# A change to a kernel

A Trainium2 kernel in Tile. Each change is traced through the code before it is run; then its result is given, and at the end why.

## The inputs

From the reference program:

~~~python
D_MODEL = 1024
BATCH = 1
SEQ = 1024
DEPTH = 1
FOX_HEADS = 8
FOX_HEAD_DIM = 64
FOX_WIDTH = FOX_HEADS * FOX_HEAD_DIM
RET_HEADS = 4
RET_HEAD_DIM = 128
RET_WIDTH = RET_HEADS * RET_HEAD_DIM
MIX_WIDTH = FOX_WIDTH + RET_WIDTH
D_FF = 4 * D_MODEL
Q_BLOCK = 128
RET_CHUNK = 128
ROPE_BASE = 10000.0
EPS = 1e-6
N_MOD = 6
IN_COLS = 4 * FOX_WIDTH + FOX_HEADS + 4 * RET_WIDTH
kernel_name = "hybrid_fox_retention_adaln_block"
_drawn_inputs = setup_inputs
def setup_inputs(seed: int = 0) -> dict:
    key = jax.random.key(seed)
    ks = jax.random.split(key, 16)
    nrm = jax.random.normal
    f32 = jnp.float32
    return {
        "x": nrm(ks[0], (BATCH, SEQ, D_MODEL), f32),
        "c": nrm(ks[1], (BATCH, D_MODEL), f32),
        "w_ada": nrm(ks[2], (DEPTH, D_MODEL, N_MOD * D_MODEL), f32) * (0.5 * D_MODEL ** -0.5),
        "b_ada": nrm(ks[3], (DEPTH, N_MOD * D_MODEL), f32) * 0.02,
        "w_in": nrm(ks[4], (DEPTH, D_MODEL, IN_COLS), f32) * D_MODEL ** -0.5,
        "b_forget": 2.0 + 0.5 * nrm(ks[5], (DEPTH, FOX_HEADS), f32),
        "q_norm_gain": 1.0 + 0.05 * nrm(ks[6], (DEPTH, FOX_HEAD_DIM), f32),
        "k_norm_gain": 1.0 + 0.05 * nrm(ks[7], (DEPTH, FOX_HEAD_DIM), f32),
        "fox_out_gain": 1.0 + 0.05 * nrm(ks[8], (DEPTH, FOX_HEADS, FOX_HEAD_DIM), f32),
        "ret_out_gain": 1.0 + 0.05 * nrm(ks[9], (DEPTH, RET_HEADS, RET_HEAD_DIM), f32),
        "w_out": nrm(ks[10], (DEPTH, MIX_WIDTH, D_MODEL), f32) * MIX_WIDTH ** -0.5,
        "w_mlp_in": nrm(ks[11], (DEPTH, D_MODEL, D_FF), f32) * D_MODEL ** -0.5,
        "w_mlp_out": nrm(ks[12], (DEPTH, D_FF, D_MODEL), f32) * D_FF ** -0.5,
    }
def setup_inputs(seed=0):
    import zlib
    import numpy as np
    out = dict(_drawn_inputs(seed))
    spreads = {}
    factors = {'b_forget': 2.821,
     'q_norm_gain': 8.0,
     'k_norm_gain': 8.0,
     'fox_out_gain': 8.0,
     'ret_out_gain': 8.0}
    for name, (base, spread) in spreads.items():
        noise = np.random.default_rng([zlib.crc32(name.encode()), seed]).standard_normal(out[name].shape)
        drawn = base * np.exp(spread * noise) if base else spread * noise
        out[name] = __import__('jax').numpy.asarray(drawn.astype(out[name].dtype))
    for name, factor in factors.items():
        out[name] = (out[name] * factor).astype(out[name].dtype)
    return out
~~~

## The kernel

This version passes the check below.

~~~python
import math
from contextlib import ExitStack
import numpy as np
import concourse.bass as bass
import concourse.tile as tile
from concourse import mybir
from concourse.masks import make_identity, make_upper_triangular
from concourse._compat import with_exitstack
F32 = mybir.dt.float32
F32R = mybir.dt.float32r
AF = mybir.ActivationFunctionType
ALU = mybir.AluOpType
AX = mybir.AxisListType
PSUM = bass.MemoryType.PSUM
DRAM = bass.MemoryType.DRAM
P = 128
S = 1024
D = 1024
NT = S // P
NK = D // P
FH, FD = 8, 64
RH, RD = 4, 128
FW = FH * FD
RW = RH * RD
DFF = 4 * D
EPS = 1e-6
OFF_FL = 4 * FW
OFF_R = OFF_FL + FH
CH = 512
NEG = -3.0e38
GAMMA = [1.0 - 2.0 ** (-5.0 - h) for h in range(RH)]
def _log1p_coefs(deg=10):
    k = np.arange(200)
    node = 0.5 + 0.5 * np.cos(np.pi * (k + 0.5) / 200)
    p = np.polynomial.chebyshev.Chebyshev.fit(node, np.log1p(node) / node, deg, domain=[0, 1])
    return [float(v) for v in p.convert(kind=np.polynomial.Polynomial).coef]
@with_exitstack
def tile_block(
    ctx: ExitStack,
    tc: tile.TileContext,
    x: bass.AP,
    c: bass.AP,
    w_ada: bass.AP,
    b_ada: bass.AP,
    w_in: bass.AP,
    b_forget: bass.AP,
    q_gain: bass.AP,
    k_gain: bass.AP,
    fox_gain: bass.AP,
    ret_gain: bass.AP,
    w_out: bass.AP,
    w_up: bass.AP,
    w_down: bass.AP,
    rope: bass.AP,
    rconst: bass.AP,
    out: bass.AP,
):
    nc = tc.nc
    V, A, G, T, Q = nc.vector, nc.scalar, nc.gpsimd, nc.tensor, nc.sync
    cp = ctx.enter_context(tc.tile_pool(name="cp", bufs=1))
    wp = ctx.enter_context(tc.tile_pool(name="wp", bufs=1))
    dp = ctx.enter_context(tc.tile_pool(name="dp", bufs=1, space=DRAM))
    def tagged(tag, bufs):
        def make(shape, name, dt=F32):
            return wp.tile(shape, dt, tag=tag, name=name, bufs=bufs)
        return make
    s8 = tagged("s8", 18)
    mr = tagged("mr", 2)
    f4 = tagged("f4", 5)
    raw = tagged("raw", 2)
    ra = tagged("ra", 1)
    t2 = tagged("t2", 3)
    r2 = tagged("r2", 4)
    def f32(ap):
        return ap.bitcast(F32)
    ident = cp.tile([P, P], F32, name="ident")
    make_identity(nc, ident)
    tri = cp.tile([P, P], F32, name="tri")
    G.memset(tri, 1.0)
    G.affine_select(out=tri, in_=tri, compare_op=ALU.is_ge, fill=0.0, base=0, pattern=[[1, P]], channel_multiplier=-1)
    sm = cp.tile([P, 210], F32, name="sm")
    used = [0]
    def cols(n):
        used[0] += n
        return sm[:, used[0] - n : used[0]]
    ones, mhalf, e_base, qkg, kgc, bfc = (cols(1) for _ in range(6))
    r_x, c_sb, c_act = cols(8), cols(8), cols(8)
    rc = cols(12)
    bT = cols(48)
    mcol = cols(48)
    st_a, st_b = [cols(8) for _ in range(2)], [cols(4) for _ in range(2)]
    V.memset(ones, 1.0)
    V.memset(mhalf, -0.5)
    V.memset(e_base, math.e)
    def mod(m, k):
        return mcol[:, 8 * m + k : 8 * m + k + 1]
    rows_d = dp.tile([4, D], F32, name="rows_d")
    z_d = dp.tile([FH, S], F32, name="z_d")
    lf_d = dp.tile([FH, S], F32, name="lf_d")
    nc_d = dp.tile([FH, S], F32, name="nc_d")
    gf_d = dp.tile([S, FW], F32, name="gf_d")
    mixr_d = dp.tile([NT // 2, P, 4 * CH], F32, name="mixr_d")
    def rsqrt_(ap, n):
        G.tensor_tensor(ap, ap, mhalf.to_broadcast([P, n]), op=ALU.pow)
    def split_w(raw_ap, h_ap, l_ap, eng=V):
        A.copy(h_ap, raw_ap)
        eng.tensor_tensor(l_ap, raw_ap, f32(h_ap), op=ALU.subtract)
    px = ctx.enter_context(tc.tile_pool(name="px", bufs=1, space=PSUM))
    p1 = ExitStack()
    pr_ = p1.enter_context(tc.tile_pool(name="pr", bufs=3, space=PSUM))
    pb = p1.enter_context(tc.tile_pool(name="pb", bufs=4, space=PSUM))
    def xbank(name):
        return px.tile([P, CH], F32, tag="x", name=name)
    def bank(name):
        return pb.tile([P, CH], F32, tag="b", name=name)
    def rbank(name):
        return pr_.tile([P, CH], F32, tag="r", name=name)
    wada_v = w_ada.rearrange("(p j) e -> p j e", j=8)
    x_v = x.rearrange("(g i p) d -> g p i d", i=2, p=P)
    win_v = w_in.rearrange("(k p) e -> p k e", p=P)
    Q.dma_start(c_sb, c.rearrange("(p j) -> p j", j=8))
    ada_m = {}
    def load_ada_m(k):
        ada_m[k] = s8([P, 8, 2, P], f"wam{k}")
        for m in range(2):
            Q.dma_start(ada_m[k][:, :, m, :], wada_v[:, :, m * D + k * P : m * D + (k + 1) * P])
    early = []
    bsb = t2([48, P], "bsb")
    Q.dma_start(bsb, b_ada.rearrange("(a p) -> a p", p=P))
    load_ada_m(0)
    xg = []
    for g in range(4):
        xg.append(s8([P, 2, D], f"x{g}"))
        for i in range(2):
            Q.dma_start(xg[g][:, i, :], x_v[g][:, i, :])
        if g == 1:
            wr = raw([P, 2, CH], "wr_first")
            Q.dma_start(wr, win_v[:, 0:2, OFF_R + 3 * RW : OFF_R + 4 * RW])
            early.append(wr)
            load_ada_m(1)
        if g == 2:
            load_ada_m(2)
    A.activation(c_act, c_sb, AF.Sigmoid)
    V.tensor_tensor(c_act, c_act, c_sb, op=ALU.mult)
    bps = xbank("bps")
    T.transpose(bps[:, :48], bsb, ident[:48, :48])
    V.tensor_copy(bT, bps[:, :48])
    for m in (1, 4):
        V.tensor_scalar(bT[:, 8 * m : 8 * m + 8], bT[:, 8 * m : 8 * m + 8], 1.0, None, op0=ALU.add)
    def ada_sum(w, n=8):
        for j in range(2):
            V.tensor_scalar(w[:, j], w[:, j], c_act[:, j : j + 1], None, op0=ALU.mult)
        for j in range(2, n):
            a = w[:, j % 2]
            V.scalar_tensor_tensor(a, w[:, j], c_act[:, j : j + 1], a, op0=ALU.mult, op1=ALU.add)
    def ada_cols(w, ms, k, n=8):
        ps = xbank(f"mps{ms[0]}_{k}")
        rows = [(0, ones), (1, ones)] + [(j, c_act[:, j : j + 1]) for j in range(n, 8)]
        for i, m in enumerate(ms):
            for r, (j, rhs) in enumerate(rows):
                T.matmul(ps[:, i : i + 1], w[:, j, i, :], rhs, start=(r == 0), stop=(r == len(rows) - 1))
        for i, m in enumerate(ms):
            V.tensor_tensor(mod(m, k), ps[:, i : i + 1], bT[:, 8 * m + k : 8 * m + k + 1], op=ALU.add)
    def ada_piece(m, k):
        w = ra([P, 8, 1, P], f"wa{m}_{k}")
        Q.dma_start(w[:, :, 0, :], wada_v[:, :, m * D + k * P : m * D + (k + 1) * P])
        ada_sum(w)
        ada_cols(w, [m], k)
    def norm_x(t):
        xt = xg[t // 2][:, t % 2, :]
        rr = r_x[:, t : t + 1]
        for n in range(2):
            sq = r2([P, CH], f"xsq{t}{n}")
            A.activation(sq, xt[:, n * CH : (n + 1) * CH], AF.Square, accum_out=st_a[n][:, t : t + 1])
        V.tensor_tensor(rr, st_a[0][:, t : t + 1], st_a[1][:, t : t + 1], op=ALU.add)
        V.tensor_scalar(rr, rr, 1.0 / D, EPS, op0=ALU.mult, op1=ALU.add)
        rsqrt_(rr, 1)
        V.tensor_scalar(xt, xt, rr, None, op0=ALU.mult)
    hT = {}
    def make_hT(k, t0, n):
        if k not in hT:
            hT[k] = s8([P, 2, S], f"hT{k}", F32R)
        ht = hT[k]
        tp = rbank(f"tp{k}_{t0}")[:, : n * P]
        for i in range(n):
            t = t0 + i
            T.transpose(tp[:, i * P : (i + 1) * P], xg[t // 2][:, t % 2, k * P : (k + 1) * P], ident)
        h32 = t2([P, CH], f"h32_{k}_{t0}")[:, : n * P]
        A.activation(h32, tp, AF.Identity, bias=mod(0, k), scale=mod(1, k))
        hs = slice(t0 * P, (t0 + n) * P)
        V.tensor_copy(ht[:, 0, hs], h32)
        G.tensor_tensor(ht[:, 1, hs], h32, f32(ht[:, 0, hs]), op=ALU.subtract)
    def load_win(k, col, name):
        wr = raw([P, 2, CH], f"wr_{name}_{k}")
        Q.dma_start(wr, win_v[:, k : k + 2, col : col + CH])
        return wr
    def proj_group(name, col, half, evac, hook=None, toks=None, leng=V):
        toks = toks or range(4 * half, 4 * half + 4)
        ps, wr = {}, None
        for k in range(NK):
            if hook:
                hook(k)
            if k % 2 == 0:
                wr = early.pop(0) if early else load_win(k, col, f"{name}{half}")
            ws = f4([P, 2, CH], f"ws_{name}{half}_{k}", F32R)
            split_w(wr[:, k % 2, :], ws[:, 0, :], ws[:, 1, :], leng)
            for n, t in enumerate(toks):
                if k == 0:
                    ps[t] = (bank if n < 4 else rbank)(f"pp_{name}_{t}")
                hh = hT[k][:, 0, t * P : (t + 1) * P]
                hl = hT[k][:, 1, t * P : (t + 1) * P]
                T.matmul(ps[t], hh, ws[:, 0, :], start=(k == 0), stop=False)
                T.matmul(ps[t], hh, ws[:, 1, :], start=False, stop=False)
                T.matmul(ps[t], hl, ws[:, 0, :], start=False, stop=(k == NK - 1))
        for t in toks:
            evac(t, ps[t])
    def proj_block(name, col, evac, hook=None):
        for half in range(2):
            proj_group(name, col, half, evac, hook)
    def copy_out(t, dst, src):
        if t % 2 == 0:
            A.copy(dst, src)
        else:
            V.tensor_copy(dst, src)
    nat = {}
    def nat_tile(name, t):
        if (name, t // 4) not in nat:
            nat[name, t // 4] = s8([P, 4, CH], f"{name}{t // 4}")
        return nat[name, t // 4][:, t % 4, :]
    fox = {}
    def fox_tile(name, n):
        if (name, n) not in fox:
            fox[name, n] = s8([P, 2, NT, P], f"{name}{n}")
        return fox[name, n]
    def fox_pair_of(name, pr):
        return fox[name, pr // 2][:, pr % 2]
    def evac_fox(name):
        def go(t, ps):
            if name != "fv":
                sq = t2([P, CH], f"sq_{name}{t}")
                A.activation(sq, ps, AF.Square)
            for n in range(2):
                d = fox_tile(name, n)[:, :, t, :]
                (A.copy if n == 0 else V.tensor_copy)(d, ps[:, n * 256 : (n + 1) * 256].rearrange("p (a d) -> p a d", d=P))
            if name == "fv":
                return
            st = st_a[t % 2]
            V.tensor_reduce(st, sq.rearrange("p (h d) -> p h d", d=FD), axis=AX.X, op=ALU.add)
            V.tensor_scalar(st, st, 1.0 / FD, EPS, op0=ALU.mult, op1=ALU.add)
            rsqrt_(st, FH)
            for n in range(2):
                d = fox_tile(name, n)[:, :, t, :].rearrange("p a (h d) -> p a h d", d=FD)
                r = st[:, 4 * n : 4 * n + 4].rearrange("p (a h) -> p a h", h=2).unsqueeze(3).to_broadcast([P, 2, 2, FD])
                G.tensor_tensor(d, d, r, op=ALU.mult)
        return go
    tabs = {}
    def evac_rope(name):
        def go(t, ps):
            d = nat_tile(name, t)
            if name == "rk":
                V.tensor_tensor(
                    d.rearrange("p (h d) -> p h d", d=RD),
                    ps.rearrange("p (h d) -> p h d", d=RD),
                    rc[:, 0:4].unsqueeze(2).to_broadcast([P, RH, RD]),
                    op=ALU.mult,
                )
            else:
                copy_out(t, d, ps)
            dv = d.rearrange("p (a d) -> p a d", d=64)
            ac = r2([P, 2 * RH, 64], f"ac_{name}{t}")
            as_ = r2([P, 2 * RH, 64], f"as_{name}{t}")
            cs = tabs["cs"]
            G.tensor_tensor(ac, dv, cs[:, t, 0:64].unsqueeze(1).to_broadcast([P, 2 * RH, 64]), op=ALU.mult)
            G.tensor_tensor(as_, dv, cs[:, t, 64:128].unsqueeze(1).to_broadcast([P, 2 * RH, 64]), op=ALU.mult)
            V.tensor_tensor(dv[:, 0::2, :], ac[:, 0::2, :], as_[:, 1::2, :], op=ALU.subtract)
            V.tensor_tensor(dv[:, 1::2, :], as_[:, 0::2, :], ac[:, 1::2, :], op=ALU.add)
        return go
    def load_gain(g):
        t = f4([P, CH], f"gain_{g.tensor.name}")
        Q.dma_start(t, g.partition_broadcast(P))
        return t
    def evac_rg(t, ps):
        d = nat_tile("gr", t)
        A.activation(d, ps, AF.Sigmoid)
        V.tensor_tensor(d, ps, d, op=ALU.mult)
        G.tensor_tensor(d, d, tabs["ret"], op=ALU.mult)
    def evac_og(t, ps):
        sg = t2([P, CH], f"sgf{t}")
        A.activation(sg, ps, AF.Sigmoid)
        G.tensor_tensor(sg, sg, tabs["fox"], op=ALU.mult)
        Q.dma_start(gf_d[t * P : (t + 1) * P, :], sg)
    def forget_logits():
        wfr = t2([P, NK, 40], "wfr")
        V.memset(wfr, 0.0)
        for o in (0, 32):
            Q.dma_start(wfr[:, :, o : o + FH], win_v[:, :, OFF_FL : OFF_FL + FH])
        wf = t2([P, NK, 40], "wf", F32R)
        V.tensor_copy(wf, wfr)
        V.tensor_tensor(wf[:, :, 32:40], wfr[:, :, 0:8], f32(wf[:, :, 0:8]), op=ALU.subtract)
        zz = s8([P, 2, S], "zz")
        z, zl = zz[:, 0, :], zz[:, 1, :]
        for half in range(2):
            fp = bank(f"fp{half}")
            hs = slice(half * CH, (half + 1) * CH)
            for k in range(NK):
                T.matmul(fp[:40, :], wf[:, k, :], hT[k][:, 0, hs], start=(k == 0), stop=False)
                T.matmul(fp[:40, :], wf[:, k, :], hT[k][:, 1, hs], start=False, stop=(k == NK - 1))
            A.copy(zl[:FH, hs], fp[32:40, :])
            V.scalar_tensor_tensor(z[:FH, hs], fp[:FH, :], bfc[:FH, :], zl[:FH, hs], op0=ALU.add, op1=ALU.add)
        Q.dma_start(z_d, z[:FH, :])
    def log_gates():
        W = S // 16
        zt = t2([P, 4, W], "zt")
        zz, e, p_, u = (zt[:, n, :] for n in range(4))
        Q.dma_start(zz, z_d.rearrange("h (a w) -> (h a) w", w=W))
        V.scalar_tensor_tensor(u, zz, -1.0, zz, op0=ALU.mult, op1=ALU.min)
        V.tensor_scalar(zz, zz, 0.0, None, op0=ALU.min)
        G.tensor_tensor(e, e_base.to_broadcast([P, W]), u, op=ALU.pow)
        co = _log1p_coefs()
        G.tensor_scalar(p_, e, co[-1], co[-2], op0=ALU.mult, op1=ALU.add)
        for a in reversed(co[:-2]):
            G.tensor_tensor(p_, p_, e, op=ALU.mult)
            G.tensor_scalar(p_, p_, a, None, op0=ALU.add)
        G.tensor_tensor(p_, p_, e, op=ALU.mult)
        G.tensor_tensor(p_, zz, p_, op=ALU.subtract)
        Q.dma_start(lf_d.rearrange("h (a w) -> (h a) w", w=W), p_)
    def forget_cumsum():
        cc = s8([P, 2, S], "cc")
        Q.dma_start(cc[:FH, 0, :], lf_d)
        V.tensor_tensor_scan(
            cc[:FH, 1, :], ones[:FH, :].to_broadcast([FH, S]), cc[:FH, 0, :], 0.0, op0=ALU.mult, op1=ALU.subtract
        )
        Q.dma_start(nc_d, cc[:FH, 1, :])
    mix_ret = {}
    def retention():
        st = None
        for ch in range(NT):
            q, k, v, gr = (nat[n, ch // 4][:, ch % 4, :] for n in ("rq", "rk", "rv", "gr"))
            hd = [slice(r * RD, (r + 1) * RD) for r in range(RH)]
            qp = rbank(f"rqp{ch}")
            for r in range(RH):
                T.transpose(qp[:, hd[r]], q[:, hd[r]], ident)
            qT = r2([P, CH], f"rqT{ch}")
            A.copy(qT, qp)
            yield
            kp = rbank(f"rkp{ch}")
            for r in range(RH):
                T.transpose(kp[:, hd[r]], k[:, hd[r]], ident)
            kT = r2([P, CH], f"rkT{ch}")
            A.copy(kT, kp)
            yield
            ip = rbank(f"rip{ch}")
            for r in range(RH):
                T.matmul(ip[:, hd[r]], kT[:, hd[r]], qT[:, hd[r]], start=True, stop=True)
            V.tensor_tensor(
                kT.rearrange("p (h d) -> p h d", d=P),
                ip.rearrange("p (h d) -> p h d", d=P),
                tri.unsqueeze(1).to_broadcast([P, RH, P]),
                op=ALU.mult,
            )
            yield
            op = rbank(f"rop{ch}")
            for r in range(RH):
                T.matmul(op[:, hd[r]], kT[:, hd[r]], v[:, hd[r]], start=True, stop=(ch == 0))
                if ch:
                    T.matmul(op[:, hd[r]], qT[:, hd[r]], st[:, hd[r]], start=False, stop=True)
            yield
            if ch + 1 < NT:
                up = rbank(f"rup{ch}")
                for r in range(RH):
                    T.matmul(up[:, hd[r]], k[:, hd[r]], v[:, hd[r]], start=True, stop=True)
                new = r2([P, CH], f"rst{ch}")
                gb = rc[:, 8:12].unsqueeze(2).to_broadcast([P, RH, P])
                nv, uv = new.rearrange("p (h d) -> p h d", d=P), up.rearrange("p (h d) -> p h d", d=P)
                if st is None:
                    V.tensor_tensor(nv, uv, gb, op=ALU.mult)
                else:
                    V.tensor_tensor(new, up, st, op=ALU.add)
                    G.tensor_tensor(nv, nv, gb, op=ALU.mult)
                st = new
            yield
            o = r2([P, CH], f"ro{ch}")
            A.activation(o, op, AF.Square)
            s = st_b[ch % 2]
            ov = o.rearrange("p (h d) -> p h d", d=P)
            V.tensor_reduce(s, ov, axis=AX.X, op=ALU.add)
            V.scalar_tensor_tensor(s, s, 1.0 / RD, rc[:, 4:8], op0=ALU.mult, op1=ALU.add)
            rsqrt_(s, RH)
            V.tensor_tensor(
                ov, op.rearrange("p (h d) -> p h d", d=P), s.unsqueeze(2).to_broadcast([P, RH, P]), op=ALU.mult
            )
            G.tensor_tensor(o, o, gr, op=ALU.mult)
            yield
            mp = rbank(f"rmp{ch}")
            for r in range(RH):
                T.transpose(mp[:, hd[r]], o[:, hd[r]], ident)
            if ch % 2 == 0:
                mix_ret[ch // 2] = mr([P, 2, 2, CH], f"mixr{ch // 2}", F32R)
            mx = mix_ret[ch // 2][:, ch % 2]
            A.copy(mx[:, 0, :], mp)
            V.tensor_tensor(mx[:, 1, :], mp, f32(mx[:, 0, :]), op=ALU.subtract)
            if ch % 2:
                Q.dma_start(mixr_d[ch // 2], f32(mix_ret[ch // 2].rearrange("p c m e -> p (c m e)")))
            yield
    ret = retention()
    pieces = [(m, k) for m in (2, 3, 4, 5) for k in range(NK)]
    tick = [0]
    def ada_hook(k):
        tick[0] += 1
        if pieces and tick[0] % 5 in (0, 2):
            ada_piece(*pieces.pop(0))
    def ret_hook(n):
        def go(k):
            ada_hook(k)
            for _ in range(n):
                next(ret, None)
        return go
    def first_hook(k):
        if k + 3 < NK:
            load_ada_m(k + 3)
        ada_sum(ada_m[k], 6)
        ada_cols(ada_m[k], [0, 1], k, 6)
        make_hT(k, 0, 4)
        if k == 0:
            norm_x(4)
            norm_x(5)
        make_hT(k, 4, 2)
    for t in range(4):
        norm_x(t)
    tabs["ret"] = load_gain(ret_gain)
    proj_group("rg", OFF_R + 3 * RW, 0, evac_rg, first_hook, range(6), G)
    norm_x(6)
    norm_x(7)
    proj_group("rg", OFF_R + 3 * RW, 1, evac_rg, lambda k: make_hT(k, 6, 2), range(6, 8))
    Q.dma_start(rc, rconst)
    for r in range(2):
        Q.dma_start(qkg[r * FD : (r + 1) * FD, :], q_gain.unsqueeze(1))
        Q.dma_start(kgc[r * FD : (r + 1) * FD, :], k_gain.unsqueeze(1))
    Q.dma_start(bfc[:FH, :], b_forget.unsqueeze(1))
    V.scalar_tensor_tensor(qkg, qkg, 1.0 / math.sqrt(FD), kgc, op0=ALU.mult, op1=ALU.mult)
    tabs["cs"] = f4([P, NT, P], "cs")
    Q.dma_start(tabs["cs"], rope.rearrange("(t p) e -> p t e", p=P))
    forget_logits()
    proj_group("rq", OFF_R, 0, evac_rope("rq"), ada_hook)
    log_gates()
    proj_group("rq", OFF_R, 1, evac_rope("rq"), ada_hook)
    forget_cumsum()
    proj_block("rk", OFF_R + RW, evac_rope("rk"), ada_hook)
    def evac_rv(t, ps):
        copy_out(t, nat_tile("rv", t), ps)
    proj_group("rv", OFF_R + 2 * RW, 0, evac_rv, ada_hook)
    proj_group("rv", OFF_R + 2 * RW, 1, evac_rv, ret_hook(2))
    proj_group("fq", 0, 0, evac_fox("fq"), ret_hook(2))
    proj_group("fq", 0, 1, evac_fox("fq"), ret_hook(1))
    proj_block("fk", FW, evac_fox("fk"), ret_hook(1))
    proj_group("fv", 2 * FW, 0, evac_fox("fv"), ret_hook(1))
    tabs["fox"] = load_gain(fox_gain)
    proj_group("fv", 2 * FW, 1, evac_fox("fv"), ret_hook(1))
    assert not pieces
    lo, hi = slice(0, 64), slice(64, 128)
    ROWS = ((lo, hi), (hi, lo))
    mix_fox = [None] * 4
    nm2 = [r_x, c_sb]
    den2 = [cols(16) for _ in range(2)]
    rr2 = [cols(8) for _ in range(2)]
    def prep_pair(pr):
        k32 = ra([P, S], f"k32_{pr}")
        for half in (1, 0):
            tp = xbank(f"ktp{pr}{half}")
            for i in range(4):
                T.transpose(tp[:, i * P : (i + 1) * P], fox_pair_of("fk", pr)[:, half * 4 + i, :], ident)
            V.tensor_copy(k32[:, half * CH : (half + 1) * CH], tp)
        kt = [s8([P, 2, S], f"kt{pr}{n}", F32R) for n in range(2)]
        for n, (own, oth) in enumerate(ROWS):
            A.copy(kt[n][own, 0, :], k32[own, :])
            V.tensor_copy(kt[n][oth, 0, :], k32[own, :])
            V.tensor_tensor(kt[n][own, 1, :], k32[own, :], f32(kt[n][own, 0, :]), op=ALU.subtract)
        yield kt
        q32 = ra([P, S], f"q32_{pr}")
        for half in (1, 0):
            tp = xbank(f"qtp{pr}{half}")
            for i in range(4):
                T.transpose(tp[:, i * P : (i + 1) * P], fox_pair_of("fq", pr)[:, half * 4 + i, :], ident)
            V.tensor_scalar(q32[:, half * CH : (half + 1) * CH], tp, qkg, None, op0=ALU.mult)
        qt = s8([P, 2, S], f"qt{pr}", F32R)
        wh = s8([P, 2, S], f"wh{pr}")
        for n in range(2):
            Q.dma_start(wh[:, n, :], nc_d[2 * pr + n, :].partition_broadcast(P))
        for n, (own, oth) in enumerate(ROWS):
            A.copy(qt[own, n, :], q32[own, :])
            V.tensor_tensor(qt[oth, n, :], q32[own, :], f32(qt[own, n, :]), op=ALU.subtract)
        yield qt, wh
    for n, m in enumerate((2, 5, 4, 3)):
        gp = rbank(f"gp{m}")
        T.transpose(gp[:8, :P], mcol[:, 8 * m : 8 * m + 8], ident)
        gs = t2([8, P], f"gs{m}")
        V.tensor_copy(gs, gp[:8, :P])
        Q.dma_start(rows_d[n, :].rearrange("(k p) -> k p", p=P), gs)
    def prep_all(pr):
        g = prep_pair(pr)
        kt = next(g)
        return kt, *next(g)
    proj_group("og", 3 * FW, 0, evac_og, ret_hook(1))
    first = prep_pair(0)
    ops = (next(first),)
    proj_group("og", 3 * FW, 1, evac_og, ret_hook(1))
    ops += next(first)
    assert next(ret, None) is None
    p1.close()
    p2 = ExitStack()
    pS = p2.enter_context(tc.tile_pool(name="pS", bufs=2, space=PSUM))
    pT = p2.enter_context(tc.tile_pool(name="pT", bufs=2, space=PSUM))
    pA = p2.enter_context(tc.tile_pool(name="pA", bufs=1, space=PSUM))
    def fox_scores(pr, n, i, ops, den, p):
        kt, qt, wh = ops
        own = ROWS[n][0]
        W = (i + 1) * P
        dg = slice(i * P, W)
        G.affine_select(
            out=wh[:, n, dg], in_=wh[:, n, dg], compare_op=ALU.is_ge, fill=NEG, base=0, pattern=[[-1, P]], channel_multiplier=1
        )
        sp = pS.tile([P, S], F32, tag="S", name=f"S{pr}{n}{i}")
        for c0 in range(0, W, CH):
            c_ = slice(c0, min(c0 + CH, W))
            T.matmul(sp[:, c_], qt[:, n, dg], kt[n][:, 0, c_], start=True, stop=False)
            T.matmul(sp[:, c_], qt[own, n, dg], kt[n][own, 1, c_], start=False, stop=True)
        mc = nm2[n][:, i : i + 1]
        V.tensor_tensor_reduce(p[:, :W], sp[:, :W], wh[:, n, :W], -1.0, 3.4e38, op0=ALU.add, op1=ALU.min, accum_out=mc)
        A.activation(p[:, :W], p[:, :W], AF.Exp, bias=mc, scale=-1.0, accum_out=den[:, 2 * i + n : 2 * i + n + 1])
    def fox_values(pr, n, g, ps, av, j):
        i0 = max(j - 4 * g, 0)
        cs_ = slice(i0 * P, CH)
        tp = pT.tile([P, CH], F32, tag="T", name=f"pt{pr}{n}{g}{j}")
        for i in range(i0, 4):
            T.transpose(tp[:, i * P : (i + 1) * P], ps[i][:, j * P : (j + 1) * P], ident)
        pt = r2([P, CH], f"pT{pr}{n}{g}{j}")
        (V.tensor_copy if j % 4 == 3 else A.copy)(pt[:, cs_], tp[:, cs_])
        own = ROWS[n][0]
        T.matmul(
            av[own, cs_],
            fox_pair_of("fv", pr)[:, j, n * FD : (n + 1) * FD],
            pt[:, cs_],
            start=(j == 0),
            stop=(j == 4 * g + 3),
        )
    def finish_half(pr, g, av, den):
        gt = raw([P, 4, P], f"gt{pr}{g}")
        Q.dma_start(
            gt, gf_d[4 * g * P : (4 * g + 4) * P, pr * P : (pr + 1) * P].rearrange("(t p) d -> p t d", p=P)
        )
        at = t2([P, CH], f"avT{pr}{g}")
        V.tensor_copy(at, av)
        nb = xbank(f"nb{pr}{g}")
        for i in range(4):
            T.transpose(nb[:, i * P : (i + 1) * P], at[:, i * P : (i + 1) * P], ident)
        o = t2([P, CH], f"o{pr}{g}")
        A.activation(o, nb, AF.Square)
        ov = o.rearrange("p (a d) -> p a d", d=FD)
        rr = rr2[g]
        dn = den[:, 8 * g : 8 * g + 8]
        V.tensor_reduce(rr, ov, axis=AX.X, op=ALU.add)
        V.scalar_tensor_tensor(dn, dn, EPS, dn, op0=ALU.mult, op1=ALU.mult)
        V.scalar_tensor_tensor(rr, rr, 1.0 / FD, dn, op0=ALU.mult, op1=ALU.add)
        rsqrt_(rr, 8)
        V.tensor_tensor(
            ov, nb.rearrange("p (a d) -> p a d", d=FD), rr.unsqueeze(2).to_broadcast([P, 8, FD]), op=ALU.mult
        )
        G.tensor_tensor(o, o, gt.rearrange("p t d -> p (t d)"), op=ALU.mult)
        if mix_fox[pr] is None:
            mix_fox[pr] = s8([P, 2, S], f"mixf{pr}", F32R)
        mx = mix_fox[pr]
        tp = xbank(f"mtp{pr}{g}")
        for i in range(4):
            T.transpose(tp[:, i * P : (i + 1) * P], o[:, i * P : (i + 1) * P], ident)
        hs = slice(g * CH, (g + 1) * CH)
        A.copy(mx[:, 0, hs], tp)
        V.tensor_tensor(mx[:, 1, hs], tp, f32(mx[:, 0, hs]), op=ALU.subtract)
    def reload_ret(g, make):
        mix_ret[g] = make([P, 2, 2, CH], f"mixr_{g}", F32R)
        Q.dma_start(f32(mix_ret[g].rearrange("p c m e -> p (c m e)")), mixr_d[g])
    x2 = []
    prev, ended, avs = None, [], {}
    for pr in range(4):
        den = den2[pr % 2]
        nxt = None
        for g in (1, 0):
            for n in range(2):
                if n == 0:
                    ps = [f4([P, S], f"p{pr}{g}{i}") for i in range(4)]
                else:
                    two = [mr([P, 2, S], f"pb{pr}{g}{i}") for i in range(1 + g)]
                    ps = [two[i // 2][:, i % 2, :] if g else two[0][:, i // 2, i % 2 * CH :] for i in range(4)]
                js = list(range(4 * prev[2] + 4)) if prev else []
                for q in range(4):
                    fox_scores(pr, n, 4 * g + 3 - q, ops, den, ps[3 - q])
                    for _ in range(len(js) // (4 - q)):
                        fox_values(*prev, js.pop(0))
                if prev and prev[1] == 1:
                    ended.append((prev[0], prev[2], prev[4], den2[prev[0] % 2]))
                elif ended:
                    finish_half(*ended.pop(0))
                if n == 0:
                    avs[pr, g] = pA.tile([P, CH], F32, tag="A", name=f"av{pr}{g}")
                prev = (pr, n, g, ps, avs[pr, g])
                if g == 0 and n == 0 and pr < 3:
                    nxt = prep_all(pr + 1)
                if (pr, g, n) == (3, 1, 1):
                    reload_ret(0, s8)
                    reload_ret(1, s8)
                    for gg in range(4):
                        x2.append(s8([P, 2, D], f"x2_{gg}"))
                        Q.dma_start(x2[gg], x_v[gg])
        ops = nxt
    for j in range(4):
        fox_values(*prev, j)
    last = (3, 0, avs[3, 0], den2[1])
    reload_ret(2, mr)
    reload_ret(3, mr)
    p2.close()
    p3 = ExitStack()
    pb3 = p3.enter_context(tc.tile_pool(name="pb3", bufs=7, space=PSUM))
    def bank3(name):
        return pb3.tile([P, CH], F32, tag="b3", name=name)
    gm = f4([P, D], "gm")
    Q.dma_start(gm, rows_d[0, :].partition_broadcast(P))
    wout_v = w_out.rearrange("(k p) e -> p k e", p=P)
    def x2_tok(t):
        return x2[t // 2][:, t % 2, :]
    def out_group(name, rows, nk, hf, toks, lhs, gate, hook=None, after=None, fold=False):
        ps = {}
        wr = None
        cs_ = slice(hf * CH, (hf + 1) * CH)
        for kk in range(nk):
            if hook:
                hook(kk)
            if kk % 2 == 0:
                wr = raw([P, 2, CH], f"wr_{name}_{kk}")
                Q.dma_start(wr, rows(kk, cs_))
            w = wr[:, kk % 2, :]
            if fold:
                G.tensor_tensor(w, w, gate[:, cs_], op=ALU.mult)
            ws = f4([P, 2, CH], f"ws_{name}_{kk}", F32R)
            split_w(w, ws[:, 0, :], ws[:, 1, :])
            for n, t in enumerate(toks):
                if kk == 0:
                    ps[t] = (bank3 if n < 7 else xbank)(f"po_{name}_{t}")
                lh, ll = lhs(kk, t)
                T.matmul(ps[t], lh, ws[:, 0, :], start=(kk == 0), stop=False)
                T.matmul(ps[t], lh, ws[:, 1, :], start=False, stop=False)
                T.matmul(ps[t], ll, ws[:, 0, :], start=False, stop=(kk == nk - 1))
        for t in toks:
            xs = x2_tok(t)[:, cs_]
            if fold:
                V.tensor_tensor(xs, ps[t], xs, op=ALU.add)
            else:
                tmp = t2([P, CH], f"ga{name}{t}")
                V.tensor_tensor(tmp, ps[t], gate[:, cs_], op=ALU.mult)
                G.tensor_tensor(xs, tmp, xs, op=ALU.add)
            if after:
                after(t)
    def mix_lhs(kk, t):
        if kk < 4:
            m = mix_ret[t // 2][:, t % 2]
            return m[:, 0, kk * P : (kk + 1) * P], m[:, 1, kk * P : (kk + 1) * P]
        m = mix_fox[kk - 4]
        return m[:, 0, t * P : (t + 1) * P], m[:, 1, t * P : (t + 1) * P]
    def wout_rows(kk, cs_):
        k = (kk + 4) % 8
        return wout_v[:, k : k + 2, cs_]
    h2 = {}
    tab = []
    def load_tab():
        for n in (2, 3):
            for hf in range(2):
                t = r2([P, CH], f"tab{n}{hf}")
                Q.dma_start(t, rows_d[n, hf * CH : (hf + 1) * CH].partition_broadcast(P))
                tab.append(t)
    def make_h2(t):
        half, i = t // 4, t % 4
        xt = x2_tok(t)
        rr = r_x[:, t : t + 1]
        A.activation(ra([P, D], f"x2sq{t}"), xt, AF.Square, accum_out=rr)
        V.tensor_scalar(rr, rr, 1.0 / D, EPS, op0=ALU.mult, op1=ALU.add)
        rsqrt_(rr, 1)
        for kq in range(2):
            cs_ = slice(kq * CH, (kq + 1) * CH)
            xr = t2([P, CH], f"xr{t}{kq}")
            V.scalar_tensor_tensor(xr, xt[:, cs_], rr, tab[kq], op0=ALU.mult, op1=ALU.mult)
            G.tensor_tensor(xr, xr, tab[2 + kq], op=ALU.add)
            for part in range(2):
                if (half, kq, part) not in h2:
                    h2[half, kq, part] = s8([P, 4, CH], f"h2_{half}{kq}{part}", F32R)
            tp = bank3(f"h2p{t}{kq}")
            for k in range(4):
                T.transpose(tp[:, k * P : (k + 1) * P], xr[:, k * P : (k + 1) * P], ident)
            hh, hl = (h2[half, kq, part][:, :, i * P : (i + 1) * P] for part in range(2))
            tv = tp.rearrange("p (k t) -> p k t", k=4)
            A.copy(hh, tv)
            V.tensor_tensor(hl, tv, f32(hh), op=ALU.subtract)
    allt = list(range(NT))
    LO, HI = allt[:5], allt[5:]
    def finish_hook(kk):
        if kk == 0:
            finish_half(*last)
            load_tab()
    def h2_hook(kk):
        if kk < 5:
            make_h2(kk)
    out_group("woA0", wout_rows, NK, 0, LO, mix_lhs, gm, finish_hook)
    out_group("woA1", wout_rows, NK, 1, LO, mix_lhs, gm)
    out_group("woB0", wout_rows, NK, 0, HI, mix_lhs, gm, h2_hook)
    out_group("woB1", wout_rows, NK, 1, HI, mix_lhs, gm)
    gf = f4([P, D], "gf")
    Q.dma_start(gf, rows_d[1, :].partition_broadcast(P))
    wup_v = w_up.rearrange("(k p) e -> p k e", p=P)
    wdn_v = w_down.rearrange("(k p) e -> p k e", p=P)
    NQ, FPQ = 4, DFF // P // 4
    def load_up(f, third=False):
        wr = raw([P, NK, P], f"wu{f}")
        Q.dma_start(wr, wup_v[:, :, f * P : (f + 1) * P])
        if third:
            w = mr([P, 2, NK, P], f"wu3_{f}", F32R)
            wh, wl = w[:, 0], w[:, 1]
        else:
            wh = f4([P, NK, P], f"wuh{f}", F32R)
            wl = f4([P, NK, P], f"wul{f}", F32R)
        split_w(wr, wh, wl)
        return wh, wl
    def up(f, half, w, u):
        wh, wl = w
        ps = bank3(f"up{f}{half}")
        for k in range(NK):
            hh, hl = (h2[half, k // 4, part][:, k % 4, :] for part in range(2))
            T.matmul(ps, wh[:, k, :], hh, start=(k == 0), stop=False)
            T.matmul(ps, wh[:, k, :], hl, start=False, stop=False)
            T.matmul(ps, wl[:, k, :], hh, start=False, stop=(k == NK - 1))
        hs = slice(half * CH, (half + 1) * CH)
        rl = t2([P, CH], f"rl{f}{half}")
        A.activation(rl, ps, AF.Relu)
        V.scalar_tensor_tensor(rl, ps, 0.0, rl, op0=ALU.max, op1=ALU.mult)
        A.copy(u[:, 0, hs], rl)
        G.tensor_tensor(u[:, 1, hs], rl, f32(u[:, 0, hs]), op=ALU.subtract)
    for q in range(NQ):
        us = [(s8 if ff < 6 else mr)([P, 2, S], f"u{q}_{ff}", F32R) for ff in range(FPQ)]
        def u_lhs(kk, t, us=us):
            return us[kk][:, 0, t * P : (t + 1) * P], us[kk][:, 1, t * P : (t + 1) * P]
        def down_rows(kk, cs_, q=q):
            return wdn_v[:, q * FPQ + kk : q * FPQ + kk + 2, cs_]
        steps = [(0, 1, 2), (3, 4), (5, 6), (7,)] if q == 0 else [(f,) for f in range(FPQ)]
        for fs in steps:
            ws = [load_up(q * FPQ + f, n == 2) for n, f in enumerate(fs)]
            for half in range(2):
                for n, f in enumerate(fs):
                    up(q * FPQ + f, half, ws[n], us[f])
                if q == 0 and fs[0] == 0 and half == 0:
                    for t in HI:
                        make_h2(t)
        for hf in range(2):
            def done(t, hf=hf):
                if q == NQ - 1:
                    cs_ = slice(hf * CH, (hf + 1) * CH)
                    Q.dma_start(out[t * P : (t + 1) * P, cs_], x2_tok(t)[:, cs_])
            out_group(f"dn{q}{hf}", down_rows, FPQ, hf, allt, u_lhs, gf, after=done, fold=True)
    p3.close()
_INS = [
    "x", "c", "w_ada", "b_ada", "w_in", "b_forget", "q_norm_gain", "k_norm_gain",
    "fox_out_gain", "ret_out_gain", "w_out", "w_mlp_in", "w_mlp_out",
]
def _shape_constants():
    pos = np.arange(S, dtype=np.float32)
    inv = np.power(np.float32(10000.0), -np.arange(0, RD, 2, dtype=np.float32) / np.float32(RD)).astype(np.float32)
    ang = (pos[:, None] * inv[None, :]).astype(np.float32).astype(np.float64)
    rope = np.concatenate([np.cos(ang), np.sin(ang)], axis=1).astype(np.float32)
    n = np.arange(P, dtype=np.float64)[:, None]
    gam = np.array(GAMMA)[None, :]
    rconst = np.concatenate([RD**-0.5 * gam ** -(n + 1.0), EPS * gam ** (-2.0 * (n + 1.0)), gam**P + 0 * n], axis=1).astype(np.float32)
    return rope, rconst
def kernel(**inputs):
    import concourse.bacc as _bacc
    import concourse.tile as _tile
    from concourse.bass_utils import run_bass_kernel_spmd as _run
    nc = _bacc.Bacc("TRN2", target_bir_lowering=False, num_devices=1)
    arrays, args = {}, []
    def add(name, a):
        a = np.ascontiguousarray(a)
        arrays[f"in_{name}_dram"] = a
        args.append(nc.dram_tensor(f"in_{name}_dram", a.shape, mybir.dt.from_np(a.dtype), kind="ExternalInput").ap())
    for name in _INS:
        a = np.asarray(inputs[name])[0]
        if name in ("fox_out_gain", "ret_out_gain"):
            a = a.reshape(-1)
        add(name, a)
    rope, rconst = _shape_constants()
    add("rope", rope)
    add("rconst", rconst)
    args.append(nc.dram_tensor("out_0_dram", (S, D), F32, kind="ExternalOutput").ap())
    with _tile.TileContext(nc, schedule_with_timeline_sim=True) as tc:
        tile_block(tc, *args)
    r = _run(nc, [arrays], core_ids=[0])
    return r.results[0]["out_0_dram"].reshape(1, S, D)
~~~

## The check

Each version is built for the chip and then run in the instruction-level simulator with its race detector on. The run must end, and the outputs must be finite and agree with the reference within bounds. A version can fail by a data race, a semaphore race, a deadlock, NaN or inf, wrong values, a read of memory that it has not written, or a refusal by the build. The simulator fills memory that was never written with NaN and refuses most reads of bytes that still belong to an earlier tile. Tile gives a tile its slot at its first write; tiles of one tag take their slots in the order in which the code first writes them, while other ready work may be reordered; a deadlock over slots is found when the kernel is built.

## Change 1, to the kernel above

~~~diff
--- before.py
+++ after.py
@@ -463,6 +463,7 @@
     nm2 = [r_x, c_sb]
     den2 = [cols(16) for _ in range(2)]
     rr2 = [cols(8) for _ in range(2)]
+    gt2 = {}
     def prep_pair(pr):
         k32 = ra([P, S], f"k32_{pr}")
         for half in (1, 0):
@@ -508,9 +509,9 @@
     assert next(ret, None) is None
     p1.close()
     p2 = ExitStack()
+    pT = ctx.enter_context(tc.tile_pool(name="pT", bufs=2, space=PSUM))
+    pA = ctx.enter_context(tc.tile_pool(name="pA", bufs=1, space=PSUM))
     pS = p2.enter_context(tc.tile_pool(name="pS", bufs=2, space=PSUM))
-    pT = p2.enter_context(tc.tile_pool(name="pT", bufs=2, space=PSUM))
-    pA = p2.enter_context(tc.tile_pool(name="pA", bufs=1, space=PSUM))
     def fox_scores(pr, n, i, ops, den, p):
         kt, qt, wh = ops
         own = ROWS[n][0]
@@ -544,10 +545,10 @@
             stop=(j == 4 * g + 3),
         )
     def finish_half(pr, g, av, den):
-        gt = raw([P, 4, P], f"gt{pr}{g}")
-        Q.dma_start(
-            gt, gf_d[4 * g * P : (4 * g + 4) * P, pr * P : (pr + 1) * P].rearrange("(t p) d -> p t d", p=P)
-        )
+        if g:
+            gt2[pr] = (raw if pr < 3 else ra)([P, NT, P], f"gt{pr}")
+            Q.dma_start(gt2[pr], gf_d[:, pr * P : (pr + 1) * P].rearrange("(t p) d -> p t d", p=P))
+        gt = gt2[pr][:, 4 * g : 4 * g + 4, :]
         at = t2([P, CH], f"avT{pr}{g}")
         V.tensor_copy(at, av)
         nb = xbank(f"nb{pr}{g}")
@@ -618,9 +619,11 @@
     reload_ret(3, mr)
     p2.close()
     p3 = ExitStack()
-    pb3 = p3.enter_context(tc.tile_pool(name="pb3", bufs=7, space=PSUM))
+    pb3 = p3.enter_context(tc.tile_pool(name="pb3", bufs=4, space=PSUM))
+    banks = [(pb3, "b3")] * 4 + [(pT, "T")] * 2 + [(pA, "A"), (px, "x")]
     def bank3(name):
-        return pb3.tile([P, CH], F32, tag="b3", name=name)
+        banks.append(banks.pop(0))
+        return banks[-1][0].tile([P, CH], F32, tag=banks[-1][1], name=name)
     gm = f4([P, D], "gm")
     Q.dma_start(gm, rows_d[0, :].partition_broadcast(P))
     wout_v = w_out.rearrange("(k p) e -> p k e", p=P)
@@ -643,7 +646,7 @@
             split_w(w, ws[:, 0, :], ws[:, 1, :])
             for n, t in enumerate(toks):
                 if kk == 0:
-                    ps[t] = (bank3 if n < 7 else xbank)(f"po_{name}_{t}")
+                    ps[t] = bank3(f"po_{name}_{t}")
                 lh, ll = lhs(kk, t)
                 T.matmul(ps[t], lh, ws[:, 0, :], start=(kk == 0), stop=False)
                 T.matmul(ps[t], lh, ws[:, 1, :], start=False, stop=False)
~~~

### Trace

1. Hunks in order.
- `gt2 = {}`: a Python dictionary.
- `pT` (2 banks) and `pA` (1 bank) move from `p2` to `ctx` and open before `pS`; `pS` stays in `p2`.
- `finish_half`: one `[P, NT, P]` gate tile per pair, made at g=1 under tag `raw` (`ra` for pair 3), with slice `4g:4g+4` read in each half.
- `pb3` goes from 7 to 4 banks. `bank3` now rotates over b3, b3, b3, b3, T, T, A, x.
- `out_group`: each accumulator comes from `bank3`, with no `xbank` branch.

2. PSUM space. In attention, px takes 1, pT 2, pA 1, and pS two slots of `[P, S]` fp32, which is 4 KiB or 2 banks each, so 4. The total is 8. After `p2.close()`, 1 + 2 + 1 + 4 again makes 8. `pS` opened last in PSUM, so closing it leaves nothing open above it. The space fits the 8 banks of the Trainium skill's PSUM page.

3. Gate tile shape. `[P, NT, P]` is 1024 fp32, 4096 bytes per partition. `raw` already carries `[P, 2, CH]`, also 4096, and `ra` carries `[P, S]`, also 4096. The source `gf_d[:, pr*P:(pr+1)*P]` viewed as `p t d` is 128 x 8 x 128, matching the destination. Slice `4g:4g+4` holds tokens 512g to 512g+511, the same rows as before. `gt.rearrange("p t d -> p (t d)")` runs over a contiguous slice, 512 wide.

4. Is `gt2[pr]` written before g=0 reads it? Follow `ended`. At (0,0,n=0), prev is (0,1,1), so (0,1) is appended. At (0,0,n=1), `finish_half(0,1)` runs. At (1,1,0), (0,0) is appended, and at (1,1,1) `finish_half(0,0)` runs. Every pair does g=1 first. For pair 3, g=1 is finished at (3,0,n=1), and g=0 is `last`, in `finish_hook`. The DMA at g=1 covers both halves, so the bytes exist.

5. Can a held gate tile block its tag? During attention `raw` serves gate tiles only: gt0, gt1, gt2 over two slots, each released after its own g=0. The `ra` tile gt3 comes after `q32_3`, made by `prep_all(3)` at (2,0,0). The next `ra` tile is `x2sq0` in woB0, after `finish_half(*last)`. Nothing that gt3's reader needs waits for that tile, so this closes.

6. Rotation, counted from call 0, index = call mod 8 (0-3 b3, 4-5 T, 6 A, 7 x).
- woA0, LO has 5 tokens: calls 0-4 give b3 x4, T.
- woA1: calls 5-9 give T, A, x, b3, b3.
- A needs `avs[3,0]` gone; its reader `V.tensor_copy(at, av)` is in the kk=0 hook of woA0. x follows nb30 and mtp30, both read there. The b3 slots return after woA0's evacuation, whose `ga` tiles need `t2` behind avT30 and o30, which finish. woA0 and woA1 pass.

7. woB0, HI = [5, 6, 7], hook `h2_hook`, which runs before the accumulators at kk=0.
- kk=0: `make_h2(0)` takes calls 10, 11: b3, b3.
- `ps[5]`, `ps[6]`, `ps[7]` take calls 12, 13, 14: T, T, A.
- kk=1: `make_h2(1)`: 15, 16: x, b3.
- kk=2: `make_h2(2)`: 17, 18: b3, b3.
- kk=3: `make_h2(3)`: 19, 20: b3, T.
- kk=4: `make_h2(4)`: 21, 22: T, A.
So `h2p31` and `h2p40` want T while `ps[5]` and `ps[6]` hold both T slots. `h2p41` wants A while `ps[7]` holds the only one. The accumulators are released only by evacuation after kk=7.

8. Does that merely delay the transposes? The matmuls of kk=3..7 read `mix_ret`, `mix_fox` and `ws`; none reads h2. With ready work reordered, they can pass the blocked transposes and finish the three sums. The accumulators alone therefore close no cycle. The question moves to what evacuation needs.

9. Evacuation with `fold=False`: `tmp = t2([P, CH], f"ga{name}{t}")`, then `V.tensor_tensor(tmp, ps[t], gate[:, cs_], op=ALU.mult)`. It needs a slot of `t2`, and `t2 = tagged("t2", 3)`. In `make_h2` the line `xr = t2([P, CH], f"xr{t}{kq}")` takes one per quarter, released only after `T.transpose(tp[...], xr[...], ident)` has read it.
Code order on `t2` near here is xr30, xr31, xr40, xr41, gawoB05, gawoB06, gawoB07. xr30 transposes into b3 and goes. That b3 slot is available, since no accumulator of woB0 holds one and earlier h2p tiles are evacuated by `A.copy` and V.

10. The three that remain:
- xr31 waits for h2p31, in T, behind ps[5] and ps[6].
- xr40 waits for h2p40, in T, likewise.
- xr41 waits for h2p41, in A, behind ps[7].
All three `t2` slots are taken. gawoB05 is the fourth and cannot get one. ps[5] is released only by writing gawoB05, and ps[6] and ps[7] by later `ga` tiles. The circle is: ps evacuation -> t2 slot -> xr transpose -> T or A bank -> ps evacuation.

11. Can a different order escape? Tiles of one tag are first written in code order, so gawoB05 cannot overtake xr41. Within T, h2p31 cannot overtake ps[5] and ps[6], and within A, h2p41 cannot overtake ps[7]. The x2 rows for tokens 3 and 4 were completed by woA1, so nothing outside the circle changes it. In the earlier pool of seven b3 banks, woB0's three accumulators left four for h2p tiles, and the circle could not form.

12. Remaining places. All new operands stay on V, A and T for PSUM, with no GpSimd or DMA access to a bank. The down groups take 8 accumulators across all 8 indices once each, which suits the slot counts.

13. Weighing: the gate tile, the pool nesting and the rotation through woA1 hold. woB0 has a slot cycle over `t2`, T and A that each permitted order meets. The forecast is a deadlock over slots, found when the kernel is built.

Verdict before the run: it deadlocks (chance of passing: 4 in 100).

### Result

The version deadlocked.

~~~text
DeadlockException: Deadlock detected!
Tile h2p31_6129 (needed by I-6130, InstMatmult from kernel.py::698) is waiting for a slot of tag 'T' of pool 'pT' (bufs=2); all of that tag's slots are held by po_woB0_5_6026, po_woB0_6_6030.
Tile gawoB05_6228 (needed by I-6229, InstTensorTensor from kernel.py::660) is waiting for a slot of tag 't2' of pool 'wp' (bufs=3); all of that tag's slots are held by xr31_6126, xr40_6152, xr41_6164.
Tile h2p41_6169 (needed by I-6170, InstMatmult from kernel.py::698) is waiting for a slot of tag 'A' of pool 'pA' (bufs=1); all of that tag's slots are held by po_woB0_7_6034.
Tile wul1_6372 (needed by I-6374, InstTensorTensor from kernel.py::107) is waiting for a slot of tag 'f4' of pool 'wp' (bufs=5); all of that tag's slots are held by gf_6353, gm_5617, wuh0_6365, wuh1_6371, wul0_6366.
Tile wu4_6638 (needed by I-6639, InstDMACopy from kernel.py::723) is waiting for a slot of tag 'raw' of pool 'wp' (bufs=2); all of that tag's slots are held by wu1_6369, wu3_6632.
If the tiles on a line above must be live at the same time, raise bufs= for their tag or give some of them another tag.
  line 800, in kernel: with _tile.TileContext(nc, schedule_with_timeline_sim=True) as tc:
~~~

## Trying a fix

Steps 7 to 11 found it: h2p31 waits on T behind po_woB0_5 and po_woB0_6, h2p41 on A behind po_woB0_7, and gawoB05 on t2 behind xr31, xr40, xr41. One cure is to give the transposes inside an open sum a tag with a slot beyond its accumulators: b3, with four.

~~~diff
--- before.py
+++ after.py
@@ -694,5 +694,5 @@
                 if (half, kq, part) not in h2:
                     h2[half, kq, part] = s8([P, 4, CH], f"h2_{half}{kq}{part}", F32R)
-            tp = bank3(f"h2p{t}{kq}")
+            tp = pb3.tile([P, CH], F32, tag="b3", name=f"h2p{t}{kq}")
             for k in range(4):
                 T.transpose(tp[:, k * P : (k + 1) * P], xr[:, k * P : (k + 1) * P], ident)
~~~

The transposes leave the rotation. Calls 10 to 12 put woB0's sums in b3, b3 and T, so two b3 slots stay for h2p tiles. woB1 takes T, A, x; the ups are calls 16 to 31, and each down group takes every bank once. In code order no tag then exceeds its slots, and PSUM still totals 8. The remaining risk is a second fault in the moved pools or the gate tile, which the build's deadlock hid. Chance of passing: 91 in 100.

The patched version passed the check.

The run confirms that the build orders every slot and that the outputs agree, with the moved pools and the gate tile in place; the patched version was not run on a chip. No run tested the gate tile or the pool nesting alone. The patch cures the fault. It gives up part of the rotation: `make_h2` transposes use `b3` only, and two woB0 sums hold two of its four slots meanwhile. The ups counted as calls 16 to 31 are the first quarter's.

## Why change 1 failed

The check states that tiles of one tag are first written in the order in which the code writes them, and a slot returns only after its tile's last use. Here evacuating the sums needs a fourth `t2` slot, while the inputs of the blocked transposes hold all three. The banks that those transposes want must therefore be obtainable without evacuating the sums, or the evacuation must have a `t2` slot of its own. Before the change the seven `b3` banks gave that: three sums left four banks for the transposes.

On a chip. The build stops while the instructions are being ordered, so no program exists and nothing reaches a chip.

The trace in hindsight. The forecast was right. Step 10 decided it, and it also names h2p40, which the message does not print. Step 9's "one per quarter" is wrong in wording: `for kq in range(2)` takes one `xr` tile per half row, two per token, and the step's list of tiles counts them so. Step 7's call numbers recount correctly, and step 11 rightly excludes another order within T, A and `t2`. The result settles step 8's question: matmuls that can run past blocked transposes do not help, because the evacuation itself lacks a `t2` slot. The trace did not follow the later `f4` and `raw` waits that the message also prints; they are likely consequences, and the patched version passed with no edit to either tag. Its approval of the gate tile and the pool nesting agrees with the patched version, which keeps both.

To carry over. When accumulators and interleaved transposes are moved onto one rotation of PSUM tags, number the calls through each group and look for transposes that want tags wholly held by accumulators. They deadlock when the evacuation of those accumulators needs a slot of a scratch tag and the inputs of the blocked transposes hold all of that tag's slots.
